# A change to a kernel

A Trainium2 kernel in Tile for eight cores. Each change is traced through the code before it is run; then its result is given, and at the end why.

## The inputs

From the reference program:

~~~python
D_MODEL = 1024
BATCH = 1
SEQ = 1024
DEPTH = 1
GRID_W = 64
CTX_LEN = 256
D_HGRN = D_MODEL // 2
HGRN_DIM = 128
HGRN_HEADS = D_HGRN // HGRN_DIM
D_FOURIER = D_MODEL - D_HGRN
FOURIER_DIM = 128
FOURIER_GROUPS = D_FOURIER // FOURIER_DIM
D_MIX = D_HGRN + D_FOURIER
N_HGRN_PROJ = 5
D_IN = N_HGRN_PROJ * D_HGRN + D_FOURIER
D_FF = ((8 * D_MODEL // 3 + 127) // 128) * 128
CHUNK = 64
EPS = 1e-6
kernel_name = "hybrid_hgrn2_fnet_convffn_dit_block"
_first_inputs = setup_float32
_narrow_inputs = setup_float32
_drawn_inputs = setup_float32
def setup_float32(seed: int = 0) -> dict:
    key = jax.random.key(0)
    ks = jax.random.split(key, 20)
    nrm = lambda k, shape, s: jax.random.normal(k, shape, jnp.float32) * s
    return {
        "x": nrm(ks[0], (BATCH, SEQ, D_MODEL), 1.0),
        "c": nrm(ks[1], (BATCH, D_MODEL), 1.0),
        "ctx": nrm(ks[2], (BATCH, CTX_LEN, D_MODEL), 1.0),
        "c_ctx": nrm(ks[3], (D_MODEL,), 1.0),
        "w_mod": nrm(ks[4], (DEPTH, D_MODEL, 6 * D_MODEL), 0.5 * D_MODEL ** -0.5),
        "b_mod": nrm(ks[5], (DEPTH, 6 * D_MODEL), 0.01),
        "norm1": 1.0 + nrm(ks[6], (DEPTH, D_MODEL), 0.01),
        "norm2": 1.0 + nrm(ks[7], (DEPTH, D_MODEL), 0.01),
        "w_in": nrm(ks[8], (DEPTH, D_MODEL, D_IN), D_MODEL ** -0.5),
        "lb_fwd": nrm(ks[9], (DEPTH + 1, D_HGRN), 0.5),
        "lb_bwd": nrm(ks[10], (DEPTH + 1, D_HGRN), 0.5),
        "hgrn_norm": 1.0 + nrm(ks[11], (DEPTH, HGRN_DIM), 0.01),
        "w_out": nrm(ks[12], (DEPTH, D_MIX, D_MODEL), D_MIX ** -0.5),
        "w_up": nrm(ks[13], (DEPTH, D_MODEL, 2 * D_FF), D_MODEL ** -0.5),
        "w_dw": nrm(ks[14], (DEPTH, 3, 3, D_FF), 1.0 / 3.0),
        "b_dw": nrm(ks[15], (DEPTH, D_FF), 0.01),
        "w_down": nrm(ks[16], (DEPTH, D_FF, D_MODEL), D_FF ** -0.5),
        "norm_f": 1.0 + nrm(ks[17], (D_MODEL,), 0.01),
    }
def setup_float32(seed=0):
    import zlib
    import numpy as np
    out = dict(_first_inputs(seed))
    spreads = {}
    factors = {}
    for name, (base, spread) in spreads.items():
        noise = np.random.default_rng([zlib.crc32(name.encode()), seed]).standard_normal(out[name].shape)
        drawn = base * np.exp(spread * noise) if base else spread * noise
        out[name] = __import__('jax').numpy.asarray(drawn.astype(out[name].dtype))
    for name, factor in factors.items():
        out[name] = (out[name] * factor).astype(out[name].dtype)
    return out
def setup_float32(seed=0):
    out = dict(_narrow_inputs(seed))
    wider = {'ctx': 12.0,
     'c_ctx': 12.0,
     'b_mod': 5.37,
     'norm1': 12.0,
     'norm2': 12.0,
     'lb_fwd': 12.0,
     'lb_bwd': 12.0,
     'hgrn_norm': 12.0,
     'b_dw': 12.0,
     'norm_f': 6.46}
    for name, times in wider.items():
        mean = out[name].mean()
        out[name] = (mean + times * (out[name] - mean)).astype(out[name].dtype)
    return out
def setup_float32(seed=0):
    import zlib
    import numpy as np
    out = dict(_drawn_inputs(seed))
    spreads = {}
    factors = {'ctx': 8.0, 'lb_fwd': 3.374, 'lb_bwd': 3.408, 'hgrn_norm': 3.027}
    for name, (base, spread) in spreads.items():
        noise = np.random.default_rng([zlib.crc32(name.encode()), seed]).standard_normal(out[name].shape)
        drawn = base * np.exp(spread * noise) if base else spread * noise
        out[name] = __import__('jax').numpy.asarray(drawn.astype(out[name].dtype))
    for name, factor in factors.items():
        out[name] = (out[name] * factor).astype(out[name].dtype)
    return out
def setup_inputs():
    return {k: jnp.asarray(v).astype(jnp.bfloat16) for k, v in setup_float32(0).items()}
~~~

## The kernel

This version passes the check below. Parts that the changes do not touch are left out, as marked.

~~~python
import numpy as np
import ml_dtypes
import concourse.bass as bass
from concourse import mybir
from concourse.libnrt import get_dma_mask_from_physical, logical_to_physical_core_id, PhysicalAddress
from contextlib import ExitStack
F32 = mybir.dt.float32
BF = mybir.dt.bfloat16
AF = mybir.ActivationFunctionType
ALU = mybir.AluOpType
GROUPS = [list(range(8))]
CORES = ("core_a", "core_b", "hbm")
EPS = 1e-6
FF = 352
MT = [(0, 128), (128, 128), (256, 96)]
def input_shard_spec():
    return {
        "w_down": (None, CORES, None),
        "w_dw": (None, None, None, CORES),
        "b_dw": (None, CORES),
    }
def _consts():
# ... lines 23 to 61 left out
    def __init__(self, tc, eng):
        self.tc, self.eng = tc, eng
    def __getattr__(self, name):
        f = getattr(self.eng, name)
        def call(*a, **k):
            r = f(*a, **k)
            if Ordered.on and r is not None:
                self.tc.keep_in_program_order(r)
            return r
        return call
def kernel(tc, ins, outs):
# ... lines 73 to 76 left out
    v_, s_, p_, t_ = (Ordered(tc, e) for e in (nc.vector, nc.scalar, nc.gpsimd, nc.tensor))
# ... lines 78 to 83 left out
    with top:
        per = top.enter_context(tc.sbuf_pool(name="per", bufs=1))
        ps = top.enter_context(tc.psum_pool(name="ps", bufs=1))
        nbank = [0, True]
        def warm(n):
            pt = bank()
            for _ in range(n):
                t_.matmul(pt[:], lhsT=wo[:, 0, 0:128], rhs=wo[:, 0, 0:512], start=True, stop=True)
        def bank(tag=None):
            if tag is None:
                nbank[0] += 1
                tag = "u" if nbank[1] and nbank[0] % 2 else "mm"
            return ps.tile([128, 512], F32, name=tag, tag=tag, bufs=4)
        def exch(o, i, stream, **kw):
            with tc.collective(replica_groups=GROUPS, shared_outs=[o], sems=1, stream=stream) as col:
                (recv,) = col.sems
                n = col.remote_dma_broadcast_einops(o, i, remote_sem=recv, **kw)
                trig = col.last_trigger
                col.wait_inc(recv, n, acquire=[o])
            return trig.ins
        def exch_n(pairs, stream, **kw):
            with tc.collective(replica_groups=GROUPS, shared_outs=[o for o, _ in pairs], sems=len(pairs), stream=stream) as col:
                ns = [col.remote_dma_broadcast_einops(o, i, remote_sem=sm, **kw) for (o, i), sm in zip(pairs, col.sems)]
                for (o, _), sm, n in zip(pairs, col.sems, ns):
                    col.wait_inc(sm, n, acquire=[o])
        with ExitStack() as es:
            er = es.enter_context(tc.sbuf_pool(name="early", bufs=1))
            csb = er.tile([128, 2, 8], BF, name="csb")
            y_.dma_start(out=csb[:, 0, :], in_=ins["c"][0, :].rearrange("(p k) -> p k", p=128))
            s_.dma_start(out=csb[:, 1, :], in_=ins["c_ctx"][:].rearrange("(p k) -> p k", p=128))
            xs = er.tile([128, 1024], BF, name="xs", tag="xa", bufs=11)
            y_.dma_start(out=xs[:], in_=ins["x"][0, bass.ds(sp * 128, 128), :])
            wmod = ins["w_mod"][0].rearrange("(p k) n -> p k n", p=128)
            wm1 = er.tile([128, 8, 256], BF, name="wm1", tag="w4")
            y_.dma_start(out=wm1[:], in_=wmod[:, :, bass.ds(sp * 256, 256)])
            prow = er.tile([77, 128], BF, name="prow")
# ... lines 120 to 126 left out
            tb = per.tile([128, 772], BF, name="tb")
# ... lines 128 to 131 left out
            for i in range(2):
                xi = er.tile([128, 1024], BF, name=f"ct{i}", tag="xa", bufs=11)
# ... lines 134 to 136 left out
            wq = er.tile([128, 8, 128], BF, name="wq")
            wf = er.tile([128, 8, 128], BF, name="wf")
            wu = er.tile([128, 8, 128], BF, name="wu")
            wvab = er.tile([128, 8, 256], BF, name="wvab")
            for i in range(8):
                xi = er.tile([128, 1024], BF, name=f"xt{i}", tag="xa", bufs=11)
# ... lines 143 to 149 left out
            wm2 = er.tile([128, 8, 512], BF, name="wm2")
            y_.dma_start(out=wm2[:], in_=wmod[:, :, bass.ds(2048 + sp * 512, 512)])
            xo = er.tile([128, 1024], BF, name="xo")
            for h in range(2):
                y_.dma_start(out=xo[h * 64:h * 64 + 64], in_=ins["x"][0, bass.ds(h * 512 + sp * 64, 64), :])
            dft = er.tile([128, 8, 514], BF, name="dft")
            y_.dma_start(out=dft[:], in_=ct["dft"][bass.ds(sdir, 1)].rearrange("o p k f -> (o p) k f"))
            wzg = er.tile([128, 8, 512], BF, name="wzg")
            y_.dma_start(out=wzg[:], in_=win[:, :, 2048:2560])
            dwr = er.tile([10, FF], BF, name="dwr")
            p_.dma_start(out=dwr[0:9], in_=ins["w_dw"][0].rearrange("a b c -> (a b) c"))
            p_.dma_start(out=dwr[9:10], in_=ins["b_dw"][:, :])
            epst = per.tile([128, 1], F32, name="epst")
            p_.memset(epst[:], EPS)
            ones = per.tile([128, 128], BF, name="ones")
            p_.memset(ones[:], 1.0)
            rmask = er.tile([128, 512], BF, name="rmask")
            p_.memset(rmask[:], 1.0)
            p_.memset(rmask[:].rearrange("p (c t) -> p c t", t=64)[:, :, 0:1], 0.0)
            def rstd_of(o, ss, name, pool, scale=1.0 / 1024):
                shp = list(ss.shape)
                ln = pool.tile(shp, F32, name=name + "l")
                s_.activation(ln[:], ss, AF.Ln, bias=epst[:shp[0]], scale=scale)
                s_.activation(o, ln[:], AF.Exp, scale=-0.5)
            ce = er.tile([128, 2, 8], F32, name="ce")
# ... lines 175 to 177 left out
            cs2 = er.tile([128, 8, 2], BF, name="cs2")
# ... lines 179 to 183 left out
            junk = er.tile([128, 1024], BF, name="junk")
            m1 = er.tile([128, 5], F32, name="m1")
            sx = er.tile([128, 2], F32, name="sx")
# ... lines 187 to 191 left out
            me1 = er.tile([128, 8, 5], F32, name="me1")
            trig1 = exch(me1[:], m1[:], "m1", repeat="R p f -> S p R f")
            klo = [er.tile([128, 512], BF, name=f"klo{i}") for i in range(2)]
# ... lines 195 to 198 left out
            for m in range(3):
                ap = per.tile([128, 18, 66], BF, name=f"ap{m}")
# ... lines 201 to 203 left out
            ssq = [er.tile([128, 1], F32, name=f"ssq{i}") for i in range(11)]
            def stat(xi, ss, eng):
                if eng == 0:
                    s_.activation(junk[:], xi[:], AF.Square, accum_out=ss)
                else:
                    v_.scalar_tensor_tensor(junk[:], xi[:], 1.0, xi[:], op0=ALU.mult, op1=ALU.mult, accum_out=ss)
            Ds = [None] * 10
            def mkD(i, r, eng=None):
                D = er.tile([128, 128], BF, name=f"D{i}")
                (eng or v_).tensor_scalar(D[:], edir, r, None, op0=ALU.mult)
                Ds[i] = D
            for i in range(2):
                stat(xt[i], ssq[i][:], i)
                r = er.tile([128, 1], F32, name=f"r{i}")
# ... lines 218 to 221 left out
            prm = per.tile([128, 80], F32, name="prm")
            v_.tensor_copy(prm[:, 0:77], pp[:, 0:77])
            v_.tensor_copy(prm[:, 77:80], tb[:, 768:771])
            A1 = er.tile([128, 2, 8], F32, name="A1")
            sh1 = er.tile([128, 2, 8], F32, name="sh1")
            m1v = me1[:, :, 0:4].rearrange("p r (j c) -> p c r j", c=2)
            flg = er.tile([128, 2], F32, name="flg")
            v_.tensor_copy(flg[:], tb[:, 768:770])
            rsl = er.tile([128, 8], F32, name="rsl")
# ... lines 231 to 238 left out
            SEG = [(0, 2), (2, 6), (6, 10)]
            hT = [er.tile([128, 8, (b - a) * 128], BF, name=f"hT{s}") for s, (a, b) in enumerate(SEG)]
            def modevac(o, src, c, k, eng):
                if eng == 0:
                    s_.activation(o, src, AF.Identity, bias=sh1[:, c, k:k + 1], scale=A1[:, c, k:k + 1])
                else:
                    v_.tensor_scalar(o, src, A1[:, c, k:k + 1], sh1[:, c, k:k + 1], op0=ALU.mult, op1=ALU.add)
            def transp(s, ks=range(8), act=(1, 3, 5, 7)):
                a, b = SEG[s]
                n = (b - a) * 128
                for k in ks:
                    pt = bank()
                    for i in range(a, b):
                        t_.matmul(pt[:, (i - a) * 128:(i - a + 1) * 128], lhsT=xt[i][:, k * 128:(k + 1) * 128], rhs=Ds[i][:], start=True, stop=True)
                    modevac(hT[s][:, k], pt[:, :n], 1 if s == 0 else 0, k, 0 if k in act else 1)
            transp(0)
# ... lines 255 to 257 left out
            lbs = er.tile([128, 2], F32, name="lbs")
            tmp2 = er.tile([128, 2], F32, name="tmp2")
            v_.tensor_scalar(tmp2[:], prm[:, 73:75], prm[:, 78:79], None, op0=ALU.mult)
            v_.scalar_tensor_tensor(lbs[:], prm[:, 75:77], prm[:, 77:78], tmp2[:], op0=ALU.mult, op1=ALU.add)
            mx = er.tile([128, 1], F32, name="mx")
            v_.tensor_tensor(mx[:], lbs[:, 0:1], lbs[:, 1:2], op=ALU.max)
            v_.tensor_scalar(lbs[:], lbs[:], mx[:], None, op0=ALU.subtract)
            s_.activation(lbs[:], lbs[:], AF.Exp)
            v_.tensor_tensor(mx[:], lbs[:, 0:1], lbs[:, 1:2], op=ALU.add)
            v_.reciprocal(mx[:], mx[:])
            lb = er.tile([128, 3], F32, name="lb")
            v_.tensor_scalar(lb[:, 0:2], lbs[:], mx[:], None, op0=ALU.mult)
            v_.tensor_scalar(lb[:, 2:3], lb[:, 1:2], -1.0, None, op0=ALU.mult)
            SN = [256, 512, 512]
            SC = [0, 4, 12]
            xat = dict(tag="xa", bufs=11)
            lf, sfs, kk_, fp = [None] * 3, [None] * 3, [None] * 3, [None] * 3
            bb, dd, kt, kT = [None] * 3, [None] * 3, [None] * 3, [None] * 3
            E2 = [er.tile([128, SN[s]], BF, name=f"E2{s}") for s in range(3)]
            vt = [er.tile([128, (b - a), 128], BF, name=f"vt{s}") for s, (a, b) in enumerate(SEG)]
            cn = [er.tile([128, 8], F32, name=f"cn{s}") for s in range(3)]
            abp = er.tile([128, 8, 193], BF, name="abp")
            with tc.issue_after(trig1):
                p_.memset(abp[:, :, 65:130], 0.0)
            def c3(x):
                return x[:].rearrange("p (c t) -> p c t", t=64)
            def fproj_mm(s):
                fp[s] = bank()
                for k in range(8):
                    t_.matmul(fp[s][:, :SN[s]], lhsT=wf[:, k], rhs=hT[s][:, k], start=(k == 0), stop=(k == 7))
            def sig1(s):
                n = SN[s]
                sfs[s] = er.tile([128, n], F32, name=f"sff{s}", tag="sf", bufs=3)
                s_.activation(sfs[s][:], fp[s][:, :n], AF.Exp, scale=-1.0)
                s_.activation(sfs[s][:], sfs[s][:], AF.Ln, bias=1.0)
            def sig2(s):
                s_.activation(sfs[s][:], sfs[s][:], AF.Exp, scale=-1.0)
            def logf(s):
                n = SN[s]
                lf[s] = er.tile([128, n], F32, name=f"lf{s}", **(xat if s else {}))
                s_.activation(lf[s][:], sfs[s][:], AF.Ln, bias=lb[:, 0:1], scale=lb[:, 1:2])
                kk_[s] = er.tile([128, n], BF, name=f"kk{s}")
                p_.tensor_scalar(kk_[s][:], sfs[s][:], lb[:, 2:3], lb[:, 1:2], op0=ALU.mult, op1=ALU.add)
            def scan(s):
                bb[s] = er.tile([128, SN[s]], F32, name=f"b{s}", **(xat if s else {}))
                v_.tensor_tensor_scan(bb[s][:], rmask[:, :SN[s]], lf[s][:], 0.0, op0=ALU.mult, op1=ALU.add)
            def dref(s):
                ref = 63 if s == 0 else 32
                b3 = c3(bb[s])
                dd[s] = er.tile([128, SN[s]], F32, name=f"d{s}", **(xat if s else {}))
                (p_ if s == 2 else v_).tensor_tensor(c3(dd[s]), b3, b3[:, :, ref:ref + 1].to_broadcast([128, SN[s] // 64, 64]), op=ALU.subtract)
            def cnpre(s):
                b3 = c3(bb[s])
                if s == 0:
                    v_.tensor_tensor(cn[0][:, 0:3], c3(dd[0])[:, 0:3, 63], b3[:, 1:4, 63], op=ALU.add)
                else:
                    v_.tensor_tensor(cn[s][:, 0:1], c3(dd[s - 1])[:, -1:, 63], b3[:, 0:1, 32], op=ALU.add)
                    v_.tensor_tensor(cn[s][:, 1:8], c3(dd[s])[:, 0:7, 63], b3[:, 1:8, 32], op=ALU.add)
            def cnexp(s):
                w = 3 if s == 0 else 8
                s_.activation(cn[s][:, 0:w], cn[s][:, 0:w], AF.Exp)
            def e2(s):
                s_.activation(E2[s][:], dd[s][:], AF.Exp, scale=-1.0)
            def ktm(s):
                kt[s] = er.tile([128, SN[s]], BF, name=f"kt{s}")
                v_.tensor_tensor(kt[s][:], kk_[s][:], E2[s][:], op=ALU.mult)
                if s:
                    p_.tensor_copy(c3(klo[s - 1])[:, :, 0:32], c3(kt[s])[:, :, 0:32])
            pk = [None] * 3
            def ktr_mm(s):
                pk[s] = bank()
                for i in range(SN[s] // 128):
                    t_.matmul(pk[s][:, i * 128:(i + 1) * 128], lhsT=kt[s][:, i * 128:(i + 1) * 128], rhs=ident, start=True, stop=True)
            def ktr_ev(s, eng):
                kT[s] = er.tile([128, SN[s]], BF, name=f"kT{s}")
                if eng == 0:
                    s_.copy(kT[s][:], pk[s][:, :SN[s]])
                else:
                    v_.tensor_copy(kT[s][:], pk[s][:, :SN[s]])
            def cnof(n):
                if n < 3:
                    return cn[0][:, n:n + 1]
                if n < 11:
                    return cn[1][:, n - 3:n - 2]
                return cn[2][:, n - 11:n - 10]
            V = [None] * 20
            R = [None] * 20
            pu = [None] * 3
            def umm(s, tiles):
                if pu[s] is None:
                    pu[s] = [bank("u"), bank("u")]
                for i in tiles:
                    for h in range(2):
                        if SC[s] + 2 * i + h < 19:
                            t_.matmul(pu[s][h][:, i * 128:(i + 1) * 128], lhsT=kT[s][h * 64:h * 64 + 64, i * 128:(i + 1) * 128], rhs=vt[s][h * 64:h * 64 + 64, i], start=True, stop=True)
            def vstep(*ns):
                for n in ns:
                    s = 0 if n < 4 else (1 if n < 12 else 2)
                    cl = n - SC[s]
                    u = pu[s][cl % 2][:, cl // 2 * 128:(cl // 2 + 1) * 128]
                    V[n] = er.tile([128, 128], F32, name=f"V{n}", tag="V", bufs=6)
                    if n == 0:
                        v_.tensor_copy(V[n][:], u)
                    else:
                        v_.scalar_tensor_tensor(V[n][:], V[n - 1][:], cnof(n - 1), u, op0=ALU.mult, op1=ALU.add)
            def rstep(*ns):
                for n in ns:
                    R[n] = er.tile([128, 128], BF, name=f"R{n}")
                    if n % 3 == 0:
                        p_.tensor_scalar(R[n][:], V[n - 1][:], cnof(n - 1), None, op0=ALU.mult)
                    else:
                        s_.activation(R[n][:], V[n - 1][:], AF.Copy, scale=cnof(n - 1))
            pv = {}
            def vproj_mm(i2):
                s = 0 if i2 == 0 else (1 if i2 < 3 else 2)
                a = SEG[s][0]
                pv[i2] = bank()
                for j in range(2):
                    i = i2 * 2 + j - a
                    for k in range(8):
                        t_.matmul(pv[i2][:, j * 128:(j + 1) * 128], lhsT=hT[s][:, k, i * 128:(i + 1) * 128], rhs=wvab[:, k, 0:128], start=(k == 0), stop=(k == 7))
            def vproj_ev(i2):
                s = 0 if i2 == 0 else (1 if i2 < 3 else 2)
                a = SEG[s][0]
                s_.copy(vt[s][:, i2 * 2 - a:i2 * 2 - a + 2], pv[i2][:, 0:256].rearrange("p (j f) -> p j f", j=2))
            def abproj(i4):
                s = 1 + i4
                for g in range(2):
                    pt = bank()
                    for j in range(2):
                        for k in range(8):
                            t_.matmul(pt[:, j * 128:(j + 1) * 128], lhsT=hT[s][:, k, (g * 2 + j) * 128:(g * 2 + j + 1) * 128], rhs=wvab[:, k, 128:256], start=(k == 0), stop=(k == 7))
                    pj = pt[:, 0:256].rearrange("p (j f) -> p j f", j=2)
                    a = i4 * 4 + g * 2
                    for lo, hi, to in ((0, 65, 0), (65, 128, 130)):
                        if g == 0:
                            s_.copy(abp[:, a:a + 2, to:to + hi - lo], pj[:, :, lo:hi])
                        else:
                            v_.tensor_copy(abp[:, a:a + 2, to:to + hi - lo], pj[:, :, lo:hi])
            pZ = None
            def dft_mm(i4):
                nonlocal pZ
                if pZ is None:
                    pZ = bank("u")
                for i in range(i4 * 4, i4 * 4 + 4):
                    for o in range(2):
                        t_.matmul(pZ[:, :257], lhsT=abp[:, i, o * 65:o * 65 + 128], rhs=dft[:, i, o * 257:(o + 1) * 257], start=(i == 0 and o == 0), stop=(i == 7 and o == 1))
            qt, qp, qL = [None] * 3, [None] * 3, [None] * 3
            def q_mm(s):
                qp[s] = bank()
                for k in range(8):
                    t_.matmul(qp[s][:], lhsT=wq[:, k], rhs=hT[s][:, k], start=(k == 0), stop=(k == 7))
            def q_act(s):
                qL[s] = er.tile([128, 512], F32, name=f"qL{s}", tag="sf", bufs=3)
                s_.activation(qL[s][:], qp[s][:], AF.Exp, scale=-1.0)
                s_.activation(qL[s][:], qL[s][:], AF.Ln, bias=1.0)
            def q_sub(s):
                p_.tensor_tensor(qL[s][:], dd[s][:], qL[s][:], op=ALU.subtract)
            def q_exp(s):
                s_.activation(qL[s][:], qL[s][:], AF.Exp)
                qt[s] = er.tile([128, 512], BF, name=f"q{s}")
                v_.tensor_tensor(qt[s][:], qp[s][:], qL[s][:], op=ALU.mult)
            AT = [er.tile([128, 4, 128], BF, name=f"AT{s}") for s in range(2)]
            sndo = [er.tile([128, 8, 2, 64], BF, name=f"sndo{s}") for s in range(2)]
            rcvb = er.tile([128, 2, 8, 2, 64], BF, name="rcvo", tag="w4")
            rcvo = [rcvb[:, s] for s in range(2)]
            pS = [None] * 3
            def scores(s):
                pS[s] = pt = bank()
                for j in range(4):
                    po = pt[:, j * 128:(j + 1) * 128].rearrange("p (c h t) -> p h c t", h=2, t=32)
                    qi = qt[s][:, j * 128:(j + 1) * 128].rearrange("p (c h t) -> p h c t", h=2, t=32)
                    t_.matmul(po[:, 0], lhsT=klo[s - 1][:, j * 128:(j + 1) * 128], rhs=qi[:, 0], start=True, stop=True)
                    t_.matmul(po[:, 1], lhsT=kt[s][:, j * 128:(j + 1) * 128], rhs=qi[:, 1], start=True, stop=True)
            def scores_ev(s):
                v_.tensor_tensor(AT[s - 1][:], mask.unsqueeze(1).to_broadcast([128, 4, 128]), pS[s][:].rearrange("p (k t) -> p k t", t=128), op=ALU.mult)
            pO = [[None] * 2 for _ in range(3)]
            def outs_mm(s):
                for g in range(2):
                    pt = pO[s][g] = bank()
                    for jj in range(2):
                        j = g * 2 + jj
                        c0 = jj * 128
                        t_.matmul(pt[:, c0:c0 + 128], lhsT=vt[s][:, j], rhs=AT[s - 1][:, j], start=True, stop=False)
                        for h in range(2):
                            t_.matmul(pt[:, c0 + h * 64:c0 + h * 64 + 64], lhsT=R[SC[s] + 2 * j + h][:], rhs=qt[s][:, j * 128 + h * 64:j * 128 + h * 64 + 64], start=False, stop=(h == 1))
            def outs_snd(s):
                for g in range(2):
                    src = pO[s][g][:, 0:256].rearrange("p (k t) -> p k t", t=64)
                    for d in range(2):
                        o = sndo[s - 1][:, 4 * g:4 * g + 4, 0] if d == 0 else sndo[s - 1][:, 4 - 4 * g:8 - 4 * g, 1]
                        i = src if d == 0 else src[:, ::-1]
                        if g == 0:
                            s_.copy(o, i)
                        else:
                            v_.tensor_copy(o, i)
                exch(rcvo[s - 1].rearrange("p r d t -> p r (d t)"), sndo[s - 1][:].rearrange("p r d t -> p r (d t)"), f"o{s}", rearrange="R p S f -> S p R f")
            hoT = er.tile([128, 8, 128], BF, name="hoT", tag="xa", bufs=11)
            xoT = er.tile([128, 8, 128], BF, name="xoT", tag="xa", bufs=11)
            ro = er.tile([128, 1], F32, name="ro")
            Do = er.tile([128, 128], BF, name="Do")
            pH = [None, None]
            def own_mm():
                for hf in range(2):
                    pH[hf] = bank()
                    for k in range(4):
                        kk = hf * 4 + k
                        t_.matmul(pH[hf][:, k * 128:(k + 1) * 128], lhsT=xo[:, kk * 128:(kk + 1) * 128], rhs=Do[:], start=True, stop=True)
            def own_ev(ks):
                for kk in ks:
                    modevac(hoT[:, kk], pH[kk // 4][:, kk % 4 * 128:(kk % 4 + 1) * 128], 0, kk, kk // 4)
            pg = None
            def gate_mm(hs):
                nonlocal pg
                if pg is None:
                    pg = bank("u")
                for h in hs:
                    for k in range(8):
                        t_.matmul(pg[:, h * 128:(h + 1) * 128], lhsT=wzg[:, k, h * 128:(h + 1) * 128], rhs=hoT[:, k], start=(k == 0), stop=(k == 7))
            def wuab():
                for hf in range(2):
                    pt = bank()
                    for k in range(4):
                        t_.matmul(pt[:, k * 128:(k + 1) * 128], lhsT=wuT[:, hf * 4 + k], rhs=csd, start=True, stop=True)
                    s_.copy(wvab[:, hf * 4:hf * 4 + 4, 128:256], pt[:].rearrange("p (k t) -> p k t", t=128))
            Ordered.on = True
            nbank[1] = True
            fproj_mm(0)
            sig1(0)
            sig2(0)
            logf(0)
            HA = (1, 4, 6)
# ... lines 490 to 494 left out
            transp(2, range(6, 8), HA)
            nbank[1] = False
            cnpre(0)
            sig1(1)
# ... lines 499 to 502 left out
            wuT = er.tile([128, 8, 128], BF, name="wuT", tag="xa", bufs=11)
            for hf in range(2):
                pt = bank()
                for k in range(4):
                    t_.matmul(pt[:, k * 128:(k + 1) * 128], lhsT=wu[:, hf * 4 + k], rhs=ident, start=True, stop=True)
                v_.tensor_copy(wuT[:, hf * 4:hf * 4 + 4], pt[:].rearrange("p (k t) -> p k t", t=128))
            fproj_mm(2)
# ... lines 510 to 522 left out
            m2 = er.tile([128, 4], F32, name="m2")
            v_.tensor_copy(m2[:], mp2[:, 0:4])
            me2 = er.tile([128, 8, 4], F32, name="me2")
            trig2 = exch(me2[:], m2[:], "m2", repeat="R p f -> S p R f")
            wo = er.tile([128, 8, 1024], BF, name="wo")
            p_.memset(wo[0:1, 4, 0:1], 0.0)
            for k in (4, 6, 0, 2):
                y_.dma_start(out=wo[:, k:k + 2], in_=ins["w_out"][0, k * 128:k * 128 + 256].rearrange("(k p) n -> p k n", p=128))
            wup = per.tile([128, 8, 2, FF], BF, name="wup")
            wupd = ins["w_up"][0].rearrange("(k p) n -> p k n", p=128)
            for h in range(2):
                y_.dma_start(out=wup[:, :, h, :], in_=wupd[:, :, bass.ds(h * 2816 + sp * FF, FF)])
            wdn = per.tile([128, 3, 1024], BF, name="wdn")
# ... lines 536 to 596 left out
            rstep(16, 17)
            abproj(0)
            scores(2)
            outs_mm(1)
# ... lines 601 to 609 left out
            for hf in range(2):
                pt = bank()
                for k in range(4):
                    kk = hf * 4 + k
                    t_.matmul(pt[:, k * 128:(k + 1) * 128], lhsT=xo[:, kk * 128:(kk + 1) * 128], rhs=ident, start=True, stop=True)
                v_.tensor_copy(xoT[:, hf * 4:hf * 4 + 4], pt[:].rearrange("p (k t) -> p k t", t=128))
            dft_mm(0)
            gate_mm((0, 1, 2, 3))
            of = er.tile([128, 2, 4, 64], F32, name="of", tag="xa", bufs=11)
            sq = er.tile([128, 2, 4, 64], BF, name="sq")
            rs = er.tile([128, 2, 256], F32, name="rs", tag="xa", bufs=11)
            rg = [x.rearrange("p (g d) e t -> p g d e t", d=2) for x in rcvo]
            prs = [bank(), bank()]
            yT = er.tile([128, 8, 128], BF, name="yT", tag="xa", bufs=11)
            def fl(x):
                return x.rearrange("p g t -> p (g t)")
            eg = er.tile([128, 512], F32, name="sfg", tag="sf", bufs=3)
            for h in range(2):
                v_.tensor_tensor(of[:, h], rg[h][:, :, 0, 0], rg[1 - h][:, :, 1, 1][:, :, ::-1], op=ALU.add)
                s_.activation(fl(sq[:, h]), fl(of[:, h]), AF.Square)
                t_.matmul(prs[h][:, 0:256], lhsT=ones[:], rhs=fl(sq[:, h]), start=True, stop=True)
            s_.activation(eg[:], pg[:], AF.Exp, scale=-1.0)
            s_.activation(eg[:], eg[:], AF.Ln, bias=1.0)
            s_.activation(eg[:], eg[:], AF.Exp, scale=-1.0)
            abproj(1)
            gate = er.tile([128, 512], F32, name="gate", tag="xa", bufs=11)
            v_.scalar_tensor_tensor(gate[:], eg[:], prm[:, 72:73], pg[:], op0=ALU.mult, op1=ALU.mult)
            for h in range(2):
                s_.activation(rs[:, h], prs[h][:, 0:256], AF.Ln, bias=epst[:], scale=1.0 / 128)
                s_.activation(rs[:, h], rs[:, h], AF.Exp, scale=-0.5)
            dft_mm(1)
            sndz = er.tile([128, 8, 64], BF, name="sndz")
            szf = sndz[:].rearrange("p s t -> p (s t)")
            s_.copy(szf[:, 0:256], pZ[:, 0:256])
            v_.tensor_scalar(szf[:, 256:512], pZ[:, 1:257][:, ::-1], prm[:, 79:80], None, op0=ALU.mult)
            rcvz = er.tile([128, 8, 64], BF, name="rcvz")
            exch(rcvz[:], sndz[:], "z", rearrange="R p S f -> S p R f")
            for h in range(2):
                v_.tensor_tensor(of[:, h], of[:, h], gate[:].rearrange("p (g h t) -> p h g t", h=2, t=64)[:, h], op=ALU.mult)
            for h in range(2):
                v_.tensor_tensor(yT[:, 0:4].rearrange("p g (h t) -> p h g t", h=2)[:, h], of[:, h], rs[:, h].rearrange("p (g t) -> p g t", t=64), op=ALU.mult)
            md2 = per.tile([128, 32], F32, name="md2")
            v_.tensor_tensor(md2[:], me2[:].rearrange("p r j -> p (r j)"), prm[:, 16:48], op=ALU.add)
            A2 = per.tile([128, 8], F32, name="A2")
            v_.scalar_tensor_tensor(A2[:], md2[:, 16:24], 1.0, prm[:, 56:64], op0=ALU.add, op1=ALU.mult)
            sh2 = er.tile([128, 8], BF, name="sh2")
            v_.tensor_copy(sh2[:], md2[:, 8:16])
            nbank[1] = True
            px = [bank() for _ in range(4)]
            for dt in range(8):
                for k in range(4):
                    t_.matmul(px[dt // 2][:, dt % 2 * 128:(dt % 2 + 1) * 128], lhsT=wo[:, k, dt * 128:(dt + 1) * 128], rhs=yT[:, k], start=(k == 0 and dt % 2 == 0), stop=False)
            pt = bank()
            rz = rcvz[:].rearrange("p (g d) t -> p d g t", d=2)
            pz = pt[:].rearrange("p (h g t) -> p h g t", h=2, t=64)
            for h in range(2):
                t_.matmul(pz[:, h], lhsT=elo, rhs=rz[:, h], start=True, stop=False)
                t_.matmul(pz[:, h], lhsT=ehi, rhs=rz[:, 1 - h], start=False, stop=True)
            s_.copy(yT[:, 4:8].rearrange("p g (h t) -> p h g t", h=2), pz)
            x1T = per.tile([128, 8, 128], BF, name="x1T")
            sq1 = er.tile([128, 8, 128], BF, name="sq1", tag="xa", bufs=11)
            x1A = er.tile([128, 8, 128], BF, name="x1A", tag="xa", bufs=11)
            for d2 in range(4):
                po = px[d2][:, 0:256].rearrange("p (j t) -> p j t", j=2)
                for j in range(2):
                    for k in range(4, 8):
                        dt = d2 * 2 + j
                        t_.matmul(po[:, j], lhsT=wo[:, k, dt * 128:(dt + 1) * 128], rhs=yT[:, k], start=False, stop=(j == 1 and k == 7))
                for j in range(2):
                    dt = d2 * 2 + j
                    v_.scalar_tensor_tensor(x1T[:, dt], po[:, j], md2[:, dt:dt + 1], xoT[:, dt], op0=ALU.mult, op1=ALU.add)
                s_.activation(sq1[:, d2 * 2:d2 * 2 + 2], x1T[:, d2 * 2:d2 * 2 + 2], AF.Square)
            for dt in range(8):
                v_.tensor_scalar(x1A[:, dt], x1T[:, dt], A2[:, dt:dt + 1], None, op0=ALU.mult)
            pt = bank()
            for dt in range(8):
                t_.matmul(pt[:, 0:128], lhsT=ones[:], rhs=sq1[:, dt], start=(dt == 0), stop=(dt == 7))
            r2 = er.tile([128, 128], F32, name="r2")
            rstd_of(r2[:], pt[:, 0:128], "r2l", er)
            h2a = [[per.tile([128, 8, 4, 64], BF, name=f"h2a{h}{g}") for g in range(2)] for h in range(2)]
            h2 = [[per.tile([128, 4, 64], BF, name=f"h2{h}{g}") for g in range(2)] for h in range(2)]
# ... lines 691 to 696 left out
            with tc.issue_after(lasth2.ins):
                bp = bank()
                for h in range(2):
                    for m, (o, n) in enumerate(MT):
                        for k in range(8):
                            t_.matmul(bp[:n, h * 3 + m:h * 3 + m + 1], lhsT=wup[:, k, h, o:o + n], rhs=sh2[:, k:k + 1], start=(k == 0), stop=(k == 7))
                bu = per.tile([128, 6], F32, name="bu")
                for m, (o, n) in enumerate(MT):
                    v_.tensor_copy(bu[:n, m:6:3], bp[:n, m:6:3])
                warm(9)
                wdf = per.tile([128, 3, 10], F32, name="wdf")
                pd = bank()
                for m, (o, n) in enumerate(MT):
                    t_.matmul(pd[:n, m * 10:(m + 1) * 10], lhsT=dwr[:, o:o + n], rhs=ident[:10, 0:10], start=True, stop=True)
                    v_.tensor_copy(wdf[:n, m], pd[:n, m * 10:(m + 1) * 10])
                nfd = per.tile([128, 8, 128], BF, name="nfd")
                for dt in range(8):
                    v_.tensor_scalar(nfd[:, dt], ident, prm[:, 64 + dt:65 + dt], None, op0=ALU.mult)
        lt = top.enter_context(tc.sbuf_pool(name="late", bufs=1, reuse_waits="tile"))
        s_.preload_act_table_set("gelu_apprx_tanh_and_others")
        def upmm(pt, m, h, hf):
            o, n = MT[m]
            for g in range(2):
                for k in range(4):
                    t_.matmul(pt[:n], lhsT=wup[:, g * 4 + k, h, o:o + n], rhs=h2a[hf][g][:, :, k], start=(g == 0 and k == 0), stop=(g == 1 and k == 3))
        def upa(m, hf):
            n = MT[m][1]
            pt = bank()
            upmm(pt, m, 0, hf)
            s_.activation(aps[m][:n, 1 + 8 * hf:9 + 8 * hf, 1:65], pt[:n].rearrange("p (r c) -> p r c", c=64), AF.Identity, bias=bu[:n, m:m + 1])
        gl = [[None] * 3 for _ in range(2)]
        uu = [[None] * 3 for _ in range(2)]
        acc = [[lt.tile([128, 8, 64], F32, name=f"acc{h}{m}") for m in range(3)] for h in range(2)]
        def taps_v(hf, ms, tps):
            for tp in tps:
                for m in ms:
                    n = MT[m][1]
                    src = aps[m][:n, tp // 3 + 8 * hf:tp // 3 + 8 * hf + 8, tp % 3:tp % 3 + 64]
                    if tp == 0:
                        v_.tensor_scalar(acc[hf][m][:n], src, wdf[:n, m, tp:tp + 1], None, op0=ALU.mult)
                    else:
                        v_.scalar_tensor_tensor(acc[hf][m][:n], src, wdf[:n, m, tp:tp + 1], acc[hf][m][:n], op0=ALU.mult, op1=ALU.add)
        def taps_p(hf, tps):
            m, n = 2, MT[2][1]
            for tp in tps:
                src = aps[m][:n, tp // 3 + 8 * hf:tp // 3 + 8 * hf + 8, tp % 3:tp % 3 + 64]
                if tp == 0:
                    s_.activation(acc[hf][m][:n], src, AF.Copy, scale=wdf[:n, m, tp:tp + 1])
                else:
                    pr = lt.tile([128, 8, 64], F32, name="pr", tag="pr", bufs=12)
                    s_.activation(pr[:n], src, AF.Copy, scale=wdf[:n, m, tp:tp + 1])
                    p_.tensor_tensor(acc[hf][m][:n], acc[hf][m][:n], pr[:n], op=ALU.add)
        def upu(m, hf):
            n = MT[m][1]
            pt = bank()
            upmm(pt, m, 1, hf)
            u = lt.tile([128, 512], BF, name=f"u{hf}{m}")
            s_.activation(u[:n], pt[:n], AF.Identity, bias=bu[:n, 3 + m:4 + m])
            uu[hf][m] = u
        def gelu(m, hf):
            n = MT[m][1]
            gl[hf][m] = lt.tile([128, 512], BF, name=f"g{hf}{m}")
            s_.activation(gl[hf][m][:n], acc[hf][m][:n].rearrange("p r c -> p (r c)"), AF.Gelu_apprx_tanh, bias=wdf[:n, m, 9:10])
        def glu(m, hf):
            n = MT[m][1]
            v_.tensor_tensor(gl[hf][m][:n], gl[hf][m][:n], uu[hf][m][:n], op=ALU.mult)
        GR = [(0, 0, 64), (1, 0, 32), (1, 32, 32)]
        sd = [[lt.tile([128, 8, 4, t], BF, name=f"sd{i}{pc}") for pc in range(2)] for i, (_, _, t) in enumerate(GR)]
        rc2 = [[lt.tile([128, 8, 4, t], BF, name=f"rc{i}{pc}") for pc in range(2)] for i, (_, _, t) in enumerate(GR)]
        def down(i, dt, eng, order=(2, 0, 1)):
            h, t0, t = GR[i]
            pt = bank()
            po = pt[:, 0:8 * t]
            for q, m in enumerate(order):
                n = MT[m][1]
                rhs = gl[h][m][:n].rearrange("p (s t) -> p s t", t=64)[:, :, t0:t0 + t]
                t_.matmul(po, lhsT=wdn[:n, m, dt * 128:(dt + 1) * 128], rhs=rhs, start=(q == 0), stop=(q == 2))
            src = po.rearrange("p (s t) -> p s t", t=t)
            o = sd[i][dt // 4][:, :, dt % 4]
            if eng == 0:
                s_.activation(o, src, AF.Copy, scale=md2[:, 24 + dt:25 + dt])
            else:
                v_.tensor_scalar(o, src, md2[:, 24 + dt:25 + dt], None, op0=ALU.mult)
            if dt % 4 == 3:
                pc = dt // 4
                exch(rc2[i][pc][:].rearrange("p r k t -> p r (k t)"), sd[i][pc][:].rearrange("p r k t -> p r (k t)"), f"d{i}{pc}", rearrange="R p S f -> S p R f")
        x2 = [lt.tile([128, 8, t], BF, name=f"x2{i}") for i, (_, _, t) in enumerate(GR)]
        sqf = [lt.tile([128, 8, t], BF, name=f"sqf{i}") for i, (_, _, t) in enumerate(GR)]
        obs = [lt.tile([t, 1024], BF, name=f"ob{i}") for i, (_, _, t) in enumerate(GR)]
        def x1of(i, pc):
            h, t0, t = GR[i]
            return x1T[:, pc * 4:pc * 4 + 4, h * 64 + t0:h * 64 + t0 + t]
        def sum_v(i, pc):
            t = GR[i][2]
            tr = lt.tile([128, 7, 4, t], F32, name="tr", tag="tr", bufs=2)
            r = rc2[i][pc]
            v_.tensor_tensor(tr[:, 0:4], r[:, 0:4], r[:, 4:8], op=ALU.add)
            v_.tensor_tensor(tr[:, 4:6], tr[:, 0:2], tr[:, 2:4], op=ALU.add)
            v_.tensor_tensor(tr[:, 6], tr[:, 4], tr[:, 5], op=ALU.add)
            v_.tensor_tensor(x2[i][:, pc * 4:pc * 4 + 4], tr[:, 6], x1of(i, pc), op=ALU.add)
            s_.activation(sqf[i][:, pc * 4:pc * 4 + 4], x2[i][:, pc * 4:pc * 4 + 4], AF.Square)
        def sum_t(i, pc):
            t = GR[i][2]
            pt = bank()
            po = pt[:, 0:4 * t]
            t_.matmul(po, lhsT=ident, rhs=x1of(i, pc), start=True, stop=False)
            for r in range(8):
                t_.matmul(po, lhsT=ident, rhs=rc2[i][pc][:, r], start=False, stop=(r == 7))
            src = po.rearrange("p (k t) -> p k t", t=t)
            s_.activation(sqf[i][:, pc * 4:pc * 4 + 4], src, AF.Square)
            v_.tensor_copy(x2[i][:, pc * 4:pc * 4 + 4], src)
        def final(i):
            t = GR[i][2]
            pss = bank()
            for dt in range(8):
                t_.matmul(pss[:t, 0:1], lhsT=sqf[i][:, dt], rhs=ones[:, 0:1], start=(dt == 0), stop=(dt == 7))
            rf = lt.tile([t, 1], F32, name=f"rf{i}")
            rstd_of(rf[:], pss[:t, 0:1], f"rfl{i}", lt)
            for hf in range(2):
                pt = bank()
                for j in range(4):
                    dt = hf * 4 + j
                    t_.matmul(pt[:t, j * 128:(j + 1) * 128], lhsT=x2[i][:, dt], rhs=nfd[:, dt], start=True, stop=True)
                sl = slice(hf * 512, (hf + 1) * 512)
                if hf == 0:
                    s_.activation(obs[i][:, sl], pt[:t], AF.Copy, scale=rf[:])
                else:
                    v_.tensor_scalar(obs[i][:, sl], pt[:t], rf[:], None, op0=ALU.mult)
# ... lines 825 to 853 left out
        taps_v(1, (0, 1), range(5, 9))
        down(0, 0, 0)
        down(0, 1, 0)
        gelu(0, 1)
        gelu(1, 1)
        down(0, 2, 0)
        glu(0, 1)
        glu(1, 1)
        down(0, 3, 1)
        gelu(2, 1)
        s_.preload_act_table_set("natural_log_exp_and_others")
        down(0, 4, 0)
        glu(2, 1)
        down(0, 5, 1)
        down(0, 6, 0)
        down(0, 7, 1)
        for dt in range(8):
            down(1, dt, dt % 2, (0, 1, 2))
            if dt == 3:
                sum_v(0, 0)
        for dt in range(8):
            down(2, dt, dt % 2)
            if dt == 3:
                sum_v(0, 1)
        sum_t(1, 0)
        final(0)
        sum_t(1, 1)
        final(1)
        sum_t(2, 0)
        sum_t(2, 1)
        final(2)
        Ordered.on = False
        oas = [lt.tile([t, 8, 1024], BF, name=f"oa{i}") for i, (_, _, t) in enumerate(GR)]
        with tc.collective(replica_groups=GROUPS, shared_outs=[o[:] for o in oas], sems=3, stream="f") as col:
# ... lines 888 to 903 left out
~~~

## The check

Each version is built for the chip and then run in the instruction-level simulator with its race detector on. The run must end, and the outputs must be finite and agree with the reference within bounds. A version can fail by a data race, a semaphore race, a deadlock, NaN or inf, wrong values, a read of memory that it has not written, or a refusal by the build. The simulator fills memory that was never written with NaN and refuses most reads of bytes that still belong to an earlier tile. Tile gives a tile its slot at its first write; tiles of one tag take their slots in the order in which the code first writes them, while other ready work may be reordered; a deadlock over slots is found when the kernel is built. The race detector takes semaphore waits and drains, with what follows from them, as order. Queue order serves between TensorE's matmuls and transposes, except in the row-tile case below; on another engine it does not order a compute instruction's write after an earlier compute instruction's read, whatever the distance. It also counts as data races, when nothing orders them, two engines on one PSUM bank and 32-partition quadrant, reads included; two matmuls from different row tiles of one tiling mode into one bank and quadrant; and two Pool instructions in which different Q7 cores both read or both write the same 16 partitions, the cores being counted from each operand's start partition. A wait on an engine's compute instruction covers its earlier compute instructions. Most reads of SBUF or PSUM bytes last written under another tensor's name are refused, padding included.

## Change 1, to the kernel above

~~~diff
--- before.py
+++ after.py
@@ -466,14 +466,12 @@
             def own_ev(ks):
                 for kk in ks:
                     modevac(hoT[:, kk], pH[kk // 4][:, kk % 4 * 128:(kk % 4 + 1) * 128], 0, kk, kk // 4)
-            pg = None
+            pg = [None, None]
             def gate_mm(hs):
-                nonlocal pg
-                if pg is None:
-                    pg = bank("u")
+                pg[hs[0] // 2] = pt = bank()
                 for h in hs:
                     for k in range(8):
-                        t_.matmul(pg[:, h * 128:(h + 1) * 128], lhsT=wzg[:, k, h * 128:(h + 1) * 128], rhs=hoT[:, k], start=(k == 0), stop=(k == 7))
+                        t_.matmul(pt[:, h % 2 * 128:(h % 2 + 1) * 128], lhsT=wzg[:, k, h * 128:(h + 1) * 128], rhs=hoT[:, k], start=(k == 0), stop=(k == 7))
             def wuab():
                 for hf in range(2):
                     pt = bank()
@@ -613,41 +611,45 @@
                     kk = hf * 4 + k
                     t_.matmul(pt[:, k * 128:(k + 1) * 128], lhsT=xo[:, kk * 128:(kk + 1) * 128], rhs=ident, start=True, stop=True)
                 v_.tensor_copy(xoT[:, hf * 4:hf * 4 + 4], pt[:].rearrange("p (k t) -> p k t", t=128))
-            dft_mm(0)
-            gate_mm((0, 1, 2, 3))
             of = er.tile([128, 2, 4, 64], F32, name="of", tag="xa", bufs=11)
             sq = er.tile([128, 2, 4, 64], BF, name="sq")
-            rs = er.tile([128, 2, 256], F32, name="rs", tag="xa", bufs=11)
+            rs = er.tile([128, 2, 4, 64], F32, name="rs", tag="xa", bufs=11)
             rg = [x.rearrange("p (g d) e t -> p g d e t", d=2) for x in rcvo]
             prs = [bank(), bank()]
             yT = er.tile([128, 8, 128], BF, name="yT", tag="xa", bufs=11)
+            eg = er.tile([128, 4, 2, 64], F32, name="sfg", tag="sf", bufs=3)
+            sndz = er.tile([128, 8, 64], BF, name="sndz")
+            szf = sndz[:].rearrange("p s t -> p (s t)")
+            rcvz = er.tile([128, 8, 64], BF, name="rcvz")
             def fl(x):
                 return x.rearrange("p g t -> p (g t)")
-            eg = er.tile([128, 512], F32, name="sfg", tag="sf", bufs=3)
+            abproj(1)
             for h in range(2):
                 v_.tensor_tensor(of[:, h], rg[h][:, :, 0, 0], rg[1 - h][:, :, 1, 1][:, :, ::-1], op=ALU.add)
                 s_.activation(fl(sq[:, h]), fl(of[:, h]), AF.Square)
+            dft_mm(0)
+            dft_mm(1)
+            for h in range(2):
                 t_.matmul(prs[h][:, 0:256], lhsT=ones[:], rhs=fl(sq[:, h]), start=True, stop=True)
-            s_.activation(eg[:], pg[:], AF.Exp, scale=-1.0)
-            s_.activation(eg[:], eg[:], AF.Ln, bias=1.0)
-            s_.activation(eg[:], eg[:], AF.Exp, scale=-1.0)
-            abproj(1)
-            gate = er.tile([128, 512], F32, name="gate", tag="xa", bufs=11)
-            v_.scalar_tensor_tensor(gate[:], eg[:], prm[:, 72:73], pg[:], op0=ALU.mult, op1=ALU.mult)
-            for h in range(2):
-                s_.activation(rs[:, h], prs[h][:, 0:256], AF.Ln, bias=epst[:], scale=1.0 / 128)
-                s_.activation(rs[:, h], rs[:, h], AF.Exp, scale=-0.5)
-            dft_mm(1)
-            sndz = er.tile([128, 8, 64], BF, name="sndz")
-            szf = sndz[:].rearrange("p s t -> p (s t)")
+            gate_mm((0, 1))
             s_.copy(szf[:, 0:256], pZ[:, 0:256])
             v_.tensor_scalar(szf[:, 256:512], pZ[:, 1:257][:, ::-1], prm[:, 79:80], None, op0=ALU.mult)
-            rcvz = er.tile([128, 8, 64], BF, name="rcvz")
             exch(rcvz[:], sndz[:], "z", rearrange="R p S f -> S p R f")
             for h in range(2):
-                v_.tensor_tensor(of[:, h], of[:, h], gate[:].rearrange("p (g h t) -> p h g t", h=2, t=64)[:, h], op=ALU.mult)
-            for h in range(2):
-                v_.tensor_tensor(yT[:, 0:4].rearrange("p g (h t) -> p h g t", h=2)[:, h], of[:, h], rs[:, h].rearrange("p (g t) -> p g t", t=64), op=ALU.mult)
+                s_.activation(fl(rs[:, h]), prs[h][:, 0:256], AF.Ln, bias=epst[:], scale=1.0 / 128)
+                s_.activation(fl(rs[:, h]), fl(rs[:, h]), AF.Exp, scale=-0.5)
+                v_.tensor_tensor(of[:, h], of[:, h], rs[:, h], op=ALU.mult)
+            gate_mm((2, 3))
+            for gh in range(2):
+                g2 = slice(gh * 2, gh * 2 + 2)
+                e = eg[:, g2].rearrange("p g h t -> p (g h t)")
+                src = pg[gh][:, 0:256]
+                s_.activation(e, src, AF.Exp, scale=-1.0)
+                s_.activation(e, e, AF.Ln, bias=1.0)
+                s_.activation(e, e, AF.Exp, scale=-1.0)
+                ofg = of[:, :, g2].rearrange("p h g t -> p g h t")
+                v_.scalar_tensor_tensor(ofg, src.rearrange("p (g h t) -> p g h t", g=2, h=2), prm[:, 72:73], ofg, op0=ALU.mult, op1=ALU.mult)
+                v_.tensor_tensor(yT[:, g2].rearrange("p g (h t) -> p g h t", h=2), ofg, eg[:, g2], op=ALU.mult)
             md2 = per.tile([128, 32], F32, name="md2")
             v_.tensor_tensor(md2[:], me2[:].rearrange("p r j -> p (r j)"), prm[:, 16:48], op=ALU.add)
             A2 = per.tile([128, 8], F32, name="A2")
@@ -655,10 +657,6 @@
             sh2 = er.tile([128, 8], BF, name="sh2")
             v_.tensor_copy(sh2[:], md2[:, 8:16])
             nbank[1] = True
-            px = [bank() for _ in range(4)]
-            for dt in range(8):
-                for k in range(4):
-                    t_.matmul(px[dt // 2][:, dt % 2 * 128:(dt % 2 + 1) * 128], lhsT=wo[:, k, dt * 128:(dt + 1) * 128], rhs=yT[:, k], start=(k == 0 and dt % 2 == 0), stop=False)
             pt = bank()
             rz = rcvz[:].rearrange("p (g d) t -> p d g t", d=2)
             pz = pt[:].rearrange("p (h g t) -> p h g t", h=2, t=64)
@@ -666,15 +664,19 @@
                 t_.matmul(pz[:, h], lhsT=elo, rhs=rz[:, h], start=True, stop=False)
                 t_.matmul(pz[:, h], lhsT=ehi, rhs=rz[:, 1 - h], start=False, stop=True)
             s_.copy(yT[:, 4:8].rearrange("p g (h t) -> p h g t", h=2), pz)
+            px = [bank() for _ in range(4)]
+            for dt in range(8):
+                for k in range(4, 8):
+                    t_.matmul(px[dt // 2][:, dt % 2 * 128:(dt % 2 + 1) * 128], lhsT=wo[:, k, dt * 128:(dt + 1) * 128], rhs=yT[:, k], start=(k == 4 and dt % 2 == 0), stop=False)
             x1T = per.tile([128, 8, 128], BF, name="x1T")
             sq1 = er.tile([128, 8, 128], BF, name="sq1", tag="xa", bufs=11)
             x1A = er.tile([128, 8, 128], BF, name="x1A", tag="xa", bufs=11)
             for d2 in range(4):
                 po = px[d2][:, 0:256].rearrange("p (j t) -> p j t", j=2)
                 for j in range(2):
-                    for k in range(4, 8):
+                    for k in range(4):
                         dt = d2 * 2 + j
-                        t_.matmul(po[:, j], lhsT=wo[:, k, dt * 128:(dt + 1) * 128], rhs=yT[:, k], start=False, stop=(j == 1 and k == 7))
+                        t_.matmul(po[:, j], lhsT=wo[:, k, dt * 128:(dt + 1) * 128], rhs=yT[:, k], start=False, stop=(j == 1 and k == 3))
                 for j in range(2):
                     dt = d2 * 2 + j
                     v_.scalar_tensor_tensor(x1T[:, dt], po[:, j], md2[:, dt:dt + 1], xoT[:, dt], op0=ALU.mult, op1=ALU.add)
@@ -703,12 +705,12 @@
                 bu = per.tile([128, 6], F32, name="bu")
                 for m, (o, n) in enumerate(MT):
                     v_.tensor_copy(bu[:n, m:6:3], bp[:n, m:6:3])
-                warm(9)
                 wdf = per.tile([128, 3, 10], F32, name="wdf")
                 pd = bank()
                 for m, (o, n) in enumerate(MT):
                     t_.matmul(pd[:n, m * 10:(m + 1) * 10], lhsT=dwr[:, o:o + n], rhs=ident[:10, 0:10], start=True, stop=True)
                     v_.tensor_copy(wdf[:n, m], pd[:n, m * 10:(m + 1) * 10])
+                warm(7)
                 nfd = per.tile([128, 8, 128], BF, name="nfd")
                 for dt in range(8):
                     v_.tensor_scalar(nfd[:, dt], ident, prm[:, 64 + dt:65 + dt], None, op0=ALU.mult)
@@ -794,7 +796,8 @@
             v_.tensor_tensor(tr[:, 4:6], tr[:, 0:2], tr[:, 2:4], op=ALU.add)
             v_.tensor_tensor(tr[:, 6], tr[:, 4], tr[:, 5], op=ALU.add)
             v_.tensor_tensor(x2[i][:, pc * 4:pc * 4 + 4], tr[:, 6], x1of(i, pc), op=ALU.add)
-            s_.activation(sqf[i][:, pc * 4:pc * 4 + 4], x2[i][:, pc * 4:pc * 4 + 4], AF.Square)
+            xx = x2[i][:, pc * 4:pc * 4 + 4]
+            v_.tensor_tensor(sqf[i][:, pc * 4:pc * 4 + 4], xx, xx, op=ALU.mult)
         def sum_t(i, pc):
             t = GR[i][2]
             pt = bank()
@@ -868,13 +871,11 @@
         down(0, 6, 0)
         down(0, 7, 1)
         for dt in range(8):
-            down(1, dt, dt % 2, (0, 1, 2))
-            if dt == 3:
-                sum_v(0, 0)
+            down(1, dt, 0, (0, 1, 2))
+        sum_v(0, 0)
         for dt in range(8):
-            down(2, dt, dt % 2)
-            if dt == 3:
-                sum_v(0, 1)
+            down(2, dt, 0)
+        sum_v(0, 1)
         sum_t(1, 0)
         final(0)
         sum_t(1, 1)
~~~

### Trace

1. The hunks, in order.
 - `pg` becomes a list. `gate_mm` takes a `bank()` per call ("mm" while `nbank[1]` is False) instead of one "u" bank, with columns `h % 2 * 128`.
 - Gate section: `rs` is reshaped to [128,2,4,64] and `eg` to [128,4,2,64]; `gate` ("xa") is removed. `abproj(1)` moves up, both `dft_mm` calls follow the squares, and the "z" exchange goes out earlier. The product order becomes of·rs, then ·pg·prm, then ·eg.
 - `px` moves behind `pt`; k 4..7 accumulate first, then k 0..3.
 - `warm(9)` becomes `warm(7)`, after `pd`.
 - `sum_v` squares on VectorE.
 - `down(1)` and `down(2)` evacuate on ScalarE only; each `sum_v(0, …)` follows its loop.

2. Gate banks: does a second head erase the first? For `hs=(2,3)`, `hs[0] // 2` is 1. Head 2 fills columns 0..127 with k=0..7, then head 3 fills 128..255. Head 3's k=0 clears the written-bits of the bank, but not data, and head 2 is already complete. By the Trainium skill's PSUM page only a group still open would lose its sum. Both groups are sequential.

3. "mm" slots, four of them, by first write: xoT 0, xoT 1, abproj a, abproj b, prs0, prs1, pg[0], pg[1]. `prs` is named before `abproj(1)`, but its slot comes at its first write, after it.
 - prs0 and prs1 wait on the VectorE copies into `xoT`.
 - pg[0] and pg[1] wait on abproj's evacuations, `s_.copy` for g=0 and `v_.tensor_copy` for g=1.
 - Those evacuations precede any ScalarE or VectorE instruction that needs pg. TensorE meets abproj, dft, prs, pg in that order, so no cycle forms.

4. The `pt` and `px` banks. With `nbank[1]` True, five untagged calls alternate tags. Two extra gate calls leave the parity unchanged, and `px` takes two banks of each tag. Earlier holders are prs, pg and pZ. Their last readers are `s_.activation`, `v_.scalar_tensor_tensor` and the two `szf` writes, none of which waits for `px`. The pz bank goes after its `s_.copy`. Later, `warm` and `pd` swap tags; `warm`'s bank has no reader and goes at its last matmul, and `pd` is read by VectorE. No hold-up follows.

5. `px` accumulation. For dt=0, k=4 has `start=True` and clears the bank's bits; k=5..7 add. For dt=1, k=4 has start False: its columns' bits are clear, so it overwrites. dt=7 does the same in px[3]. Later k=0..3 add with start False, and the final `stop` is at j=1, k=3. No second start falls in a bank, since the condition is `k == 4 and dt % 2 == 0`, and each bank holds one even dt. The sum covers k 0..7 once. `yT[:, 4:8]` is written by `s_.copy` before the first pass, and `yT[:, 0:4]` by the two `gh` trips. All of `wo` is loaded by the (4,6,0,2) loop.

6. Values of the gate. Old: of·(sigmoid·prm·pg)·rs. New: `of[:, h]` times `rs[:, h]`, then src·prm·of, then times `eg`. The same factors occur once each. Column h*128+t of the old pg becomes bank h//2, column (h%2)*128+t. For gh=1, `g2` is 2:4; src's (g h t) with g=2, h=2, t=64 covers 256 columns and matches `eg[:, 2:4]`. `ofg` puts the h axis of `of` behind g, which agrees. The target `yT[:, g2]` split as (h t) agrees with the old `yT` layout. Only rounding order in fp32 changes.

7. Operand legality of the new forms.
 - `v_.scalar_tensor_tensor` has one PSUM tensor, one SBUF tensor and a pointer scalar, so the single-PSUM-input limit holds. All start in partition 0, so no quadrant mismatch arises.
 - `ofg` has free strides g 64, h 256, t 1, which do not merge: three free dims in input and output. Could that exceed the encoding? The Trainium skill's page on scalar operands names a `tensor_tensor` layout of three 3-D patterns without an immediate; it does not give the layout for the scalar form. The earlier uses here have at most two free dims, as in `taps_v`, so they do not settle it. The second `tensor_tensor` fits three dims if the partition is not counted, which the SBUF page suggests by giving partitions their own count. This remains open as a risk of refusal.
 - In place, `ofg` is read and written element for element through one identical pattern, and fp32 two-source form takes no split-half mode.

8. Writers before readers. `eg` is written by Exp before Ln reads it. `rs` is written per h through `fl` before its product. `of` is written by the adds; `sq` reads it on ScalarE before the in-place product, and Tile tracks that write-after-read. `abp[:, 4:8]` is written by `abproj(1)` before `dft_mm(1)`, the zero columns by the earlier memset. `sndz` is fully written, 0:256 and 256:512, before `exch`.

9. Pool tags. "xa" loses `gate`; the order of, rs, yT, sq1, x1A remains, each 2048 bytes: `rs` is 512 fp32, as before. `yT` is first written after `rs`, as before. `eg` keeps 2048 bytes in "sf", whose earlier holders, the sff and qL tiles, are done with at `q_exp`. No growth.

10. Exchanges. "z" still has its own stream and `sems=1`; moving it ahead of `gate_mm((2, 3))` moves all eight cores alike. The wait count stays `n`. The d exchanges keep their order d00, d01, d10, d11, d20, d21; `sum_v(0,0)` reads `rc2[0][0]`, acquired long before.

11. Tail. `xx` is passed twice to a bf16 `tensor_tensor`, legal, and `sqf` is still whole before `final(0)`. All `down` banks released by ScalarE depend on TensorE's matmuls, which read `gl` from the earlier `gelu` and `glu`. `warm(7)` still reads `wo` inside the live "early" pool, under `issue_after`.

12. No certain fault was found. The riskiest new access is the in-place `v_.scalar_tensor_tensor` over `ofg`: its values and order close on the `ofg` rearrange and the earlier `of` product, while its three free dims leave a real chance of a build refusal. The forecast is a pass, with that refusal as the main alternative.

Verdict before the run: it passes the check (chance of passing: 66 in 100).

### Result

The version was refused by the build.

~~~text
AssertionError: scalar_tensor_tensor: in1 lowers to [[512, 128], [64, 2], [256, 2], [1, 64]], which has 3 free dimensions of more than one element; the compiler back end takes at most two besides the partition dimension (contiguous dimensions merge: slice or rearrange the operand so that they do, or issue one scalar_tensor_tensor per outer index) (the compiler back end: "ScalarTensorTensor instruction requires 2D or 3D inputs")
~~~

## Trying a fix

Step 7 raised this refusal: the message's in1, [64, 2], [256, 2], [1, 64], is `ofg` of `v_.scalar_tensor_tensor`. Each instruction must keep h fixed, so `of[:, h, g2]` merges and PSUM `src` needs two free dimensions. The following `v_.tensor_tensor` shares the three-dimensional `ofg` and is split too.

~~~diff
--- before.py
+++ after.py
@@ -648,7 +648,8 @@
                 s_.activation(e, e, AF.Ln, bias=1.0)
                 s_.activation(e, e, AF.Exp, scale=-1.0)
-                ofg = of[:, :, g2].rearrange("p h g t -> p g h t")
-                v_.scalar_tensor_tensor(ofg, src.rearrange("p (g h t) -> p g h t", g=2, h=2), prm[:, 72:73], ofg, op0=ALU.mult, op1=ALU.mult)
-                v_.tensor_tensor(yT[:, g2].rearrange("p g (h t) -> p g h t", h=2), ofg, eg[:, g2], op=ALU.mult)
+                for h in range(2):
+                    ofg = of[:, h, g2]
+                    v_.scalar_tensor_tensor(ofg, src.rearrange("p (g h t) -> p h g t", g=2, h=2)[:, h], prm[:, 72:73], ofg, op0=ALU.mult, op1=ALU.mult)
+                    v_.tensor_tensor(yT[:, g2].rearrange("p g (h t) -> p h g t", h=2)[:, h], ofg, eg[:, g2, h], op=ALU.mult)
             md2 = per.tile([128, 32], F32, name="md2")
             v_.tensor_tensor(md2[:], me2[:].rearrange("p r j -> p (r j)"), prm[:, 16:48], op=ALU.add)
~~~

Each operand now has at most two free dimensions: `ofg` is one run of 128, while `src`, `eg` and `yT` use g with step 128 and t. The two h trips cover the same elements once, with the same factors and order. Pools, banks and exchanges are unchanged; two more VectorE instructions per `gh` bring no new tile. The remaining risk is a fault elsewhere in the change that the refusal hid, such as one in the reordered slots. A pass is likely. Chance of passing: 86 in 100.

The patched version passed the check.

The pass confirms that fixing h removes the refusal, and the patch cures the fault for the check; the patched version was not run on a chip. It keeps the change and gives up only single instructions over both h. "Each instruction must keep h fixed" is too strong: fixing g would also leave two free dimensions. No run shows that the `v_.tensor_tensor` needed its split.

## Why change 1 failed

The deciding rule comes from the build message: `scalar_tensor_tensor` takes at most two free dimensions besides the partition. Neighbouring dimensions merge only where the outer step equals the inner step times its count. Before the change, this form ran over flat `gate[:]`, `eg[:]` and `pg[:]`, and the product with `of[:, h]` was a separate `tensor_tensor` for one h at a time.

On a chip. The build refuses this version, so no program exists and nothing reaches a chip.

The trace in hindsight. Step 7 reached the right operand and computed its strides correctly, then left the limit open, and step 12 ranked the pass first at 66.

The printed calls gave a hint it used only halfway: `taps_v` keeps to two free dimensions, and the old gate code never gave the scalar form more than one. The change moved the product with `of` into that form, over a permuted operand.

Step 7 also suggested that the second `tensor_tensor` fits. No run shows that: the build stopped at the earlier instruction, and the patched version splits both. The pass agrees with the rest of the trace, which found no fault in the banks, the `px` sums, the values or the exchanges. Step 4's list of earlier holders is incomplete, though: it leaves out the "u" banks that `umm` takes and `vstep` reads. Its conclusion that no hold-up follows stands with the pass.

To carry over. When a change gives `scalar_tensor_tensor` a view of several dimensions, write out each operand's free steps and counts, drop the dimensions of one element, and merge neighbours by step times count; more than two left over is refused by this build.
